# A change to a kernel

A Trainium2 kernel in Tile. Each change is traced through the code before it is run; then its result is given, and at the end why.

## The reference

~~~python
import math
import jax, jax.numpy as jnp
from jax import lax
import numpy as np
D_MODEL = 2048
BATCH = 1
SEQ = 1024
DEPTH = 1
D_MIX = D_MODEL
POOL_WIDTH = D_MIX // 2
SSM_WIDTH = D_MIX - POOL_WIDTH
POOL_WINDOWS = (2, 4, 8, 16)
N_POOL_GROUPS = len(POOL_WINDOWS)
POOL_GROUP = POOL_WIDTH // N_POOL_GROUPS
SSM_GROUP = 16
N_SSM_GROUPS = SSM_WIDTH // SSM_GROUP
SSM_STATE = 64
PLE_DIM = 256
EPS = 1e-6
DT_MIN = 1e-3
DT_MAX = 1e-1
A_RE_MAX = -1e-4
kernel_name = "hybrid_pool_s5_parallel_heads"
def rmsnorm(x, gain):
    x32 = x.astype(jnp.float32)
    y = x32 * lax.rsqrt(jnp.mean(x32 * x32, axis=-1, keepdims=True) + EPS)
    return (y * gain.astype(jnp.float32)).astype(x.dtype)
def pool_mixer(u, w_pool, pool_scale):
    B, L, _ = u.shape
    ug = u.astype(jnp.float32).reshape(B, L, N_POOL_GROUPS, POOL_GROUP)
    t = jnp.arange(L)
    outs = []
    for g, w in enumerate(POOL_WINDOWS):
        v = ug[:, :, g]
        cs = jnp.cumsum(v, axis=1)
        lagged = jnp.pad(cs, ((0, 0), (w, 0), (0, 0)))[:, :L]
        count = jnp.minimum(t + 1, w).astype(jnp.float32)[None, :, None]
        outs.append((cs - lagged) / count - v)
    pooled = jnp.stack(outs, axis=2)
    mixed = jnp.einsum('blgc,gcd->blgd', pooled, w_pool.astype(jnp.float32))
    out = mixed.reshape(B, L, POOL_WIDTH) * pool_scale.astype(jnp.float32)
    return out.astype(u.dtype)
def _scan_combine(e1, e2):
    ar1, ai1, br1, bi1 = e1
    ar2, ai2, br2, bi2 = e2
    ar = ar2 * ar1 - ai2 * ai1
    ai = ar2 * ai1 + ai2 * ar1
    br = ar2 * br1 - ai2 * bi1 + br2
    bi = ar2 * bi1 + ai2 * br1 + bi2
    return (ar, ai, br, bi)
def ssm_mixer(u, a_re, a_im, log_dt, b_re, b_im, c_re, c_im, d_skip, w_glu):
    B, L, _ = u.shape
    f32 = jnp.float32
    u32 = u.astype(f32).reshape(B, L, N_SSM_GROUPS, SSM_GROUP)
    lam_re = jnp.minimum(a_re.astype(f32), A_RE_MAX)
    lam_im = a_im.astype(f32)
    dt = jnp.exp(log_dt.astype(f32))[:, None]
    mag = jnp.exp(lam_re * dt)
    ang = lam_im * dt
    ab_re = mag * jnp.cos(ang)
    ab_im = mag * jnp.sin(ang)
    den = lam_re * lam_re + lam_im * lam_im
    n_re = ab_re - 1.0
    n_im = ab_im
    q_re = (n_re * lam_re + n_im * lam_im) / den
    q_im = (n_im * lam_re - n_re * lam_im) / den
    br = b_re.astype(f32)
    bi = b_im.astype(f32)
    bb_re = q_re[..., None] * br - q_im[..., None] * bi
    bb_im = q_re[..., None] * bi + q_im[..., None] * br
    bu_re = jnp.einsum('blgc,gnc->blgn', u32, bb_re)
    bu_im = jnp.einsum('blgc,gnc->blgn', u32, bb_im)
    shp = (1, L, N_SSM_GROUPS, SSM_STATE)
    a_re_t = jnp.broadcast_to(ab_re[None, None], shp)
    a_im_t = jnp.broadcast_to(ab_im[None, None], shp)
    _, _, s_re, s_im = lax.associative_scan(
        _scan_combine, (a_re_t, a_im_t, bu_re, bu_im), axis=1)
    y = (jnp.einsum('blgn,gcn->blgc', s_re, c_re.astype(f32))
         - jnp.einsum('blgn,gcn->blgc', s_im, c_im.astype(f32))
         + d_skip.astype(f32).reshape(N_SSM_GROUPS, SSM_GROUP) * u32)
    y = y.reshape(B, L, SSM_WIDTH)
    g = jax.nn.gelu(y)
    hg = g @ w_glu.astype(f32)
    out = hg[..., :SSM_WIDTH] * jax.nn.sigmoid(hg[..., SSM_WIDTH:])
    return out.astype(u.dtype)
def setup_inputs(seed: int = 0) -> dict:
    key = jax.random.key(seed)
    ks = jax.random.split(key, 20)
    f32 = jnp.float32
    n = lambda k, shape, s: jax.random.normal(k, shape, f32) * s
    x = jax.random.normal(ks[0], (BATCH, SEQ, D_MODEL), f32)
    p = jax.random.normal(ks[1], (DEPTH, BATCH, SEQ, PLE_DIM), f32)
    norm_gain = 1.0 + n(ks[2], (DEPTH, D_MODEL), 0.02)
    w_in = n(ks[3], (DEPTH, D_MODEL, 2 * D_MIX), D_MODEL ** -0.5)
    w_pool = n(ks[4], (DEPTH, N_POOL_GROUPS, POOL_GROUP, POOL_GROUP), POOL_GROUP ** -0.5)
    pool_scale = 1.0 + n(ks[5], (DEPTH, POOL_WIDTH), 0.02)
    a_re = -0.5 + n(ks[6], (DEPTH, N_SSM_GROUPS, SSM_STATE), 0.01)
    a_im = (math.pi * jnp.arange(SSM_STATE, dtype=f32))[None, None, :] + n(
        ks[7], (DEPTH, N_SSM_GROUPS, SSM_STATE), 0.01)
    log_dt = jax.random.uniform(ks[8], (DEPTH, N_SSM_GROUPS), f32,
                                math.log(DT_MIN), math.log(DT_MAX))
    b_scale = (2.0 * SSM_GROUP) ** -0.5
    b_re = n(ks[9], (DEPTH, N_SSM_GROUPS, SSM_STATE, SSM_GROUP), b_scale)
    b_im = n(ks[10], (DEPTH, N_SSM_GROUPS, SSM_STATE, SSM_GROUP), b_scale)
    c_scale = SSM_STATE ** -0.5
    c_re = n(ks[11], (DEPTH, N_SSM_GROUPS, SSM_GROUP, SSM_STATE), c_scale)
    c_im = n(ks[12], (DEPTH, N_SSM_GROUPS, SSM_GROUP, SSM_STATE), c_scale)
    d_skip = n(ks[13], (DEPTH, SSM_WIDTH), 1.0)
    w_glu = n(ks[14], (DEPTH, SSM_WIDTH, 2 * SSM_WIDTH), SSM_WIDTH ** -0.5)
    w_out = n(ks[15], (DEPTH, D_MIX, D_MODEL), D_MIX ** -0.5)
    w_ple = n(ks[16], (DEPTH, PLE_DIM, D_MODEL), PLE_DIM ** -0.5)
    w_ple_gate = n(ks[17], (DEPTH, D_MODEL, D_MODEL), D_MODEL ** -0.5)
    final_gain = 1.0 + n(ks[18], (D_MODEL,), 0.02)
    return {"x": x, "p": p, "norm_gain": norm_gain, "w_in": w_in, "w_pool": w_pool,
            "pool_scale": pool_scale, "a_re": a_re, "a_im": a_im, "log_dt": log_dt,
            "b_re": b_re, "b_im": b_im, "c_re": c_re, "c_im": c_im, "d_skip": d_skip,
            "w_glu": w_glu, "w_out": w_out, "w_ple": w_ple, "w_ple_gate": w_ple_gate,
            "final_gain": final_gain}
def reference(x, p, norm_gain, w_in, w_pool, pool_scale, a_re, a_im, log_dt, b_re, b_im,
              c_re, c_im, d_skip, w_glu, w_out, w_ple, w_ple_gate, final_gain):
    h = x
    for i in range(DEPTH):
        hn = rmsnorm(h, norm_gain[i])
        proj = hn @ w_in[i]
        pool_in = proj[..., :POOL_WIDTH]
        pool_gate = proj[..., POOL_WIDTH:2 * POOL_WIDTH]
        ssm_in = proj[..., 2 * POOL_WIDTH:2 * POOL_WIDTH + SSM_WIDTH]
        ssm_gate = proj[..., 2 * POOL_WIDTH + SSM_WIDTH:]
        ya = pool_mixer(pool_in, w_pool[i], pool_scale[i]) * jax.nn.silu(pool_gate)
        yb = ssm_mixer(ssm_in, a_re[i], a_im[i], log_dt[i], b_re[i], b_im[i],
                       c_re[i], c_im[i], d_skip[i], w_glu[i]) * jax.nn.silu(ssm_gate)
        h = h + jnp.concatenate([ya, yb], axis=-1) @ w_out[i]
        h = h + (p[i] @ w_ple[i]) * jax.nn.sigmoid(h @ w_ple_gate[i])
    return rmsnorm(h, final_gain)
_drawn_inputs = setup_inputs
def setup_inputs(seed=0):
    import zlib
    import numpy as np
    out = dict(_drawn_inputs(seed))
    spreads = {}
    factors = {'norm_gain': 5.666,
     'pool_scale': 22.026,
     'a_re': 64.0,
     'a_im': 41.92,
     'log_dt': 42.184,
     'b_re': 58.896,
     'b_im': 58.88,
     'c_re': 59.28,
     'c_im': 58.264,
     'final_gain': 8.054,
     'p': 7.946,
     'w_ple': 7.938,
     'w_ple_gate': 8.0}
    for name, (base, spread) in spreads.items():
        noise = np.random.default_rng([zlib.crc32(name.encode()), seed]).standard_normal(out[name].shape)
        drawn = base * np.exp(spread * noise) if base else spread * noise
        out[name] = __import__('jax').numpy.asarray(drawn.astype(out[name].dtype))
    for name, factor in factors.items():
        out[name] = (out[name] * factor).astype(out[name].dtype)
    return out
~~~

## The kernel

This version passes the check below. Parts that the changes do not touch are left out, as marked.

~~~python
from contextlib import ExitStack
import concourse.bass as bass
import concourse.tile as tile
from concourse import mybir
from concourse._compat import with_exitstack
from concourse.masks import make_identity
F32 = mybir.dt.float32
F32R = mybir.dt.float32r
I32 = mybir.dt.int32
AF = mybir.ActivationFunctionType
ALU = mybir.AluOpType
PSUM = bass.MemoryType.PSUM
DRAM = bass.MemoryType.DRAM
P = 128
L = 1024
HT = 512
D = 2048
KD = D // P
W = 1024
# ... lines 20 to 24 left out
NC = L // T
# ... lines 26 to 31 left out
X0, X1, X2 = 4, 6, 12
NW = 6
@with_exitstack
def hybrid_trunk(ctx: ExitStack, tc: tile.TileContext, x, p, norm_gain, w_in, w_pool, pool_scale,
# ... lines 36 to 38 left out
    sp = nc.sync
# ... lines 40 to 60 left out
    dr = ctx.enter_context(tc.tile_pool(name="dr", bufs=1, space=DRAM))
    ctx.enter_context(tc.manual_schedule())
    xT_d = dr.tile([D, L], F32, name="xT_d")
    u_d = dr.tile([W, T, NC], F32, name="u_d")
    g_d = dr.tile([W, T, NC], F32, name="g_d")
    sg_d = dr.tile([W, L], F32, name="sg_d")
    pg_d = dr.tile([W, L], F32, name="pg_d")
    ya_d = dr.tile([W, L], F32, name="ya_d")
    yb_d = dr.tile([W, L], F32, name="yb_d")
    cm_d = dr.tile([5, 4, 4 * P, HT], F32, name="cm_d")
    e_d = dr.tile([3 * HT, L], F32, name="e_d")
    en_d = dr.tile([L, HT], F32, name="en_d")
    ps_d = dr.tile([3 * HT, L], F32, name="ps_d")
    wl_d = dr.tile([D, HT], F32, name="wl_d")
    z_d = dr.tile([3 * HT, L], F32, name="z_d")
    gq_d = dr.tile([W, L], F32, name="gq_d")
# ... lines 77 to 79 left out
    def st(dt=F32, shape=(P, HT), name="st"):
        return st_p.tile(list(shape), dt, tag="st", name=name)
    def slot(name):
        return s_p.tile([P, 2, HT], F32R, tag="S", name=name)
    def aux(name="aux"):
        return aux_p.tile([P, HT], F32, tag="aux", name=name)
    def f(ap):
        return ap.bitcast(F32)
    def tt(eng, o, a, b, op):
        eng.tensor_tensor(out=o, in0=a, in1=b, op=op)
    def ts(eng, o, a, s1, op0, s2=None, op1=None):
        if op1 is None:
            eng.tensor_scalar(out=o, in0=a, scalar1=s1, scalar2=None, op0=op0)
        else:
            eng.tensor_scalar(out=o, in0=a, scalar1=s1, scalar2=s2, op0=op0, op1=op1)
# ... lines 95 to 124 left out
    rstd = cst.tile([P, L], F32, tag="rs", name="rstd")
# ... lines 126 to 128 left out
    steps = []
    def chunk(ap, nk):
        chunks.append({"ap": ap, "nk": nk, "raw": None, "last": None})
        return len(chunks) - 1
    def step(ch, kk, mats, pre=(), post=()):
        chunks[ch]["last"] = len(steps)
        steps.append({"ch": ch, "kk": kk, "mats": mats, "pre": list(pre), "post": list(post),
                      "w": None, "nw": 1, "dur": 1.28 * len(mats)})
    def wide_step(ch, mats, post=()):
        if ch is not None:
            chunks[ch]["last"] = len(steps)
        steps.append({"ch": ch, "kk": None, "mats": mats, "pre": [], "post": list(post),
                      "w": None, "nw": 0 if ch is None else 2, "dur": 0.64 * len(mats)})
    acts = {}
    banks = {}
# ... lines 144 to 149 stand in the diff
        for e in list(late):
            e[0] -= 1
            if e[0] < 0 or every:
                late.remove(e)
                sp.dma_start(out=e[1], in_=e[2])
    def load(c):
        ch = chunks[c]
        ch["raw"] = r_p.tile([P, 4, P], F32, tag="raw", name="raw")
        o = ch["raw"][:, 0:ch["nk"]]
        if len(ch["ap"].shape) == 2:
            o = o.rearrange("p a c -> p (a c)")
        sp.dma_start(out=o, in_=ch["ap"])
    def split(s):
        sd = steps[s]
        if sd["ch"] is None and sd["kk"] is None:
            return
        if sd["kk"] == "s":
# ... lines 167 to 170 left out
            tt(dve, w[1], src, f(w[0]), ALU.subtract)
# ... lines 172 to 180 left out
        tt(dve, w[:, 1], raw, f(w[:, 0]), ALU.subtract)
        sd["w"] = w
    def split_wide(raw):
# ... lines 184 to 186 left out
        tt(dve, lo, raw, f(hi), ALU.subtract)
        return hi, lo
    def run_mats(s):
        sd = steps[s]
        w = sd["w"]
        if sd["kk"] == "s":
            key, new, slab, prod, stop = sd["mats"]
# ... lines 194 to 196 left out
            for kp in range(4):
                a = acts[slab, prod, kp]
                for wi, ai in ((0, 0), (0, 1), (1, 0)):
                    pe.matmul(out=banks[key], lhsT=w[wi][:, kp], rhs=a[:, ai],
# ... lines 201 to 203 left out
        if sd["kk"] is None:
            for key, new, ak, cols, wk, start, stop, *part in sd["mats"]:
                part = part[0] if part else slice(0, HT)
# ... lines 207 to 210 left out
                for j, (ai, b) in enumerate(((0, hi), (0, lo), (1, hi))):
                    pe.matmul(out=banks[key][:, part], lhsT=a[:, ai, cols], rhs=b[:, part],
                              start=start and j == 0, stop=stop and j == 2)
            return
        for key, ks, start, stop in sd["mats"]:
            if start:
                banks[key] = mm_p.tile([P, HT], F32, tag="mm", name="mm")
        for i in range(2):
            for j, (wi, ai) in enumerate(((0, 0), (0, 1), (1, 0))):
# ... lines 220 to 229 left out
                return
            load(c)
            state["load"] += 1
    def emit(s):
        emit_loads()
        emit_stores()
        while (state["split"] <= min(s + SA, len(steps) - 1)
               and sum(d["nw"] for d in steps[s:state["split"] + 1]) <= NW):
            ch = steps[state["split"]]["ch"]
            if ch is not None and ch >= state["load"]:
                emit_loads()
                if ch >= state["load"]:
                    break
            split(state["split"])
            state["split"] += 1
# ... lines 245 to 250 stand in the diff
                    bg.remove(g)
            clock[1] += 2.56
        run_mats(s)
        clock[0] += sd["dur"]
        for fn in sd["post"]:
            fn()
        sd["w"] = None
    def block(wap, ks, halves, akey, bkey, post):
        n = len(ks)
        for c0 in range(0, n, 4):
            nk = min(4, n - c0)
            ch = chunk(wap[:, c0:c0 + nk], nk)
            for kk in range(0, nk, 2):
                k = c0 + kk
                mats = [((bkey, h), [(akey(ks[k + i]), h) for i in range(2)], k == 0, k + 2 == n)
# ... lines 266 to 268 left out
    def mm():
        return mm_p.tile([P, HT], F32, tag="mm", name="mm")
    PRODS = ("11", "12", "s2", "s3", "s1", "s4", "22")
    def unit_load(u, w, ks, c1, c2):
        u["raw"] = q_p.tile([P, 2, 4, 2, 256], F32, tag="Q", name="wq")
        for kh in range(2):
            k0 = ks + 4 * kh
            if c2 == c1 + 256:
                sp.dma_start(out=u["raw"][:, kh].rearrange("p k n c -> p k (n c)"),
                             in_=w[:, k0:k0 + 4, c1:c1 + 512])
            else:
                for n, c in enumerate((c1, c2)):
                    sp.dma_start(out=u["raw"][:, kh, :, n], in_=w[:, k0:k0 + 4, c:c + 256])
    def unit(u, name, slab, post):
        def quad(kh, n):
            return u["raw"][:, kh, :, n]
        def sums(i):
            if i == 2:
                u["t3"] = s_p.tile([P, 4, 256], F32, tag="S", name="t3")
                tt(dve, u["t3"], quad(1, 1), quad(0, 1), ALU.subtract)
            elif i == 3:
                tt(dve, quad(0, 1), quad(0, 1), quad(0, 0), ALU.subtract)
            elif i == 4:
                tt(dve, quad(0, 0), quad(0, 0), u["t3"], ALU.add)
            elif i == 8:
                tt(dve, quad(1, 0), quad(1, 0), quad(0, 0), ALU.subtract)
        wq = {"11": lambda: quad(0, 0), "12": lambda: quad(1, 0), "s2": lambda: quad(0, 0),
              "s3": lambda: u["t3"], "s1": lambda: quad(0, 1), "s4": lambda: quad(1, 1),
              "22": lambda: quad(1, 0)}
        bank = {"11": "a", "12": "f", "s2": "a", "s3": "e", "s1": "a", "s4": "a", "22": "e"}
        new = {"11": mm, "12": mm, "s3": aux}
        s0 = len(steps)
        for i, prod in enumerate(PRODS):
            for b in range(2):
                def src(prod=prod, b=b, i=2 * i + b):
                    sums(i)
                    return wq[prod]()[:, :, b * P:(b + 1) * P]
                steps.append({"ch": None, "kk": "s", "src": src, "pre": [], "w": None, "nw": 2,
                              "mats": ((name, bank[prod], b), new.get(prod), slab, prod, None),
                              "post": [lambda prod=prod, b=b: post(prod, b)], "dur": 2.72})
        return s0
    cmt = {}
    def pair(src, i, h):
        return src[i * P:(i + 1) * P, h * HT:(h + 1) * HT]
    def sums_load(j, src, kp, pr_):
        q = [s_p.tile([P, 2, HT], F32, tag="S", name="cq") for _ in range(2)]
        cmt["q", j, kp] = q
# ... lines 316 to 331 stand in the diff
            i = cm_d[j, int(prod[1]) - 1, kp * P:(kp + 1) * P]
        else:
            i = pair(src, pr_[int(prod[1]) - 1], int(prod[0]) - 1)
        sp.dma_start(out=f(sl[:, 1]), in_=i)
    def comb_split(slab, j, prod, kp):
        sl = cmt.pop((j, prod, kp))
        acts[slab, prod, kp] = sl
        act.copy(out=sl[:, 0], in_=f(sl[:, 1]))
        tt(dve, sl[:, 1], f(sl[:, 1]), f(sl[:, 0]), ALU.subtract)
    xq = {}
    def x_load(h, j, half=None):
        def ld(o, c, n):
            sp.dma_start(out=o, in_=x[h * HT:(h + 1) * HT, c:c + n].rearrange(
                "(t q) c -> q t c", q=P))
        if h and j == 7:
            xq[h, j] = [st(name="xl").rearrange("p (t c) -> p t c", t=4) for _ in range(2)]
# ... lines 348 to 362 left out
    def x_proc(h, j, ds=(0, 1)):
        for d in ds:
            xr = xq[h, j][d]
            k = 2 * j + d
            b = aux()
# ... lines 368 to 374 left out
            stt(sl[:, 1], xt, parT[:, k:k + 1], f(sl[:, 0]), ALU.mult, ALU.subtract)
            store(xT_d[k * P:(k + 1) * P, h * HT:(h + 1) * HT], xt, 2)
    def x_sq(h, j):
        junk = st(name="junk")
        xr = xq.pop((h, j))
# ... lines 380 to 385 left out
        w = xq.pop(("w", h, j))
# ... lines 387 to 398 left out
    def x_rstd_b(h):
        b = aux()
        dg = xq.pop(("dg", h))
# ... lines 402 to 407 left out
    def u_post(mb):
        def post(h):
            o = st(name="u")
            b = banks.pop((("u", mb), h))
            tt(dve, o.rearrange("p (t k) -> p k t", t=T), b.rearrange("p (k t) -> p k t", t=T),
               rs(h).rearrange("p (k t) -> p k t", t=T), ALU.mult)
            store(u_d[mb * P:(mb + 1) * P, :, h * 64:(h + 1) * 64],
# ... lines 415 to 417 left out
    def gate_post(nm, mb, dst):
        def post(h):
            b = banks.pop(((nm, mb), h))
# ... lines 421 to 424 left out
            if h:
                for i in range(2):
                    s, b = held.pop(0)
                    tt(dve, s, s, b, ALU.mult)
                    store(dst[mb * P:(mb + 1) * P, i * HT:(i + 1) * HT], s, 2)
# ... lines 430 to 435 left out
    def u_raw(mb):
        o = xq["u", mb] = st(name="u")
        dve.tensor_copy(out=o.rearrange("p (t k) -> p t k", t=T),
                        in_=banks.pop((("u", mb), 0)).rearrange("p (k t) -> p t k", t=T))
    def u_scale(mb):
        o = xq.pop(("u", mb))
        ov = o.rearrange("p (t k) -> p t k", t=T)
        tt(dve, ov, ov, rs(0).rearrange("p (k t) -> p t k", t=T), ALU.mult)
        store(u_d[mb * P:(mb + 1) * P, :, 0:64], ov)
    NH = 4
    first = {}
    for h in range(2):
        for c0 in range(0, KD, 4):
# ... lines 449 to 455 left out
            for kk, mb in chs:
                k = c0 + kk
                first.setdefault((h, k // 2), len(steps))
                last = k + 2 == KD
                step(*chs[kk, mb], [((("u", mb), h), [(("hn", k), h), (("hn", k + 1), h)],
                                     k == 0, last)],
                     post=[lambda mb=mb, h=h: u_post(mb)(h) if h else u_raw(mb)] if last else ())
    for (h, j), at in first.items():
        at = max(1, at - X1)
        if h or j:
            steps[at]["pre"].append(lambda h=h, j=j: x_proc(h, j))
        steps[at + 1 if h else 3 + 20 * j // 7]["pre"].append(lambda h=h, j=j: x_sq(h, j))
        if h or j >= X0:
            steps[max(1, at - X2)]["pre"].append(lambda h=h, j=j: x_load(h, j))
    for h in range(2):
        at = first[h, 7] - 4
        steps[at]["pre"].append(lambda h=h: x_rstd_a(h))
# ... lines 473 to 479 stand in the diff
    def wait(n):
        for _ in range(n):
            yield
    def both(*gens):
        gens = list(gens)
        while gens:
            gens = [g for g in gens if next(g, "end") != "end"]
            yield
    def ss_prep():
        qa = q_p.tile([P, 4096], F32, tag="Q", name="qa")
        qb = q_p.tile([P, 4096], F32, tag="Q", name="qb")
        PR = qa[:, 0:576].rearrange("p (i g) -> p i g", i=9)
        PI = qa[:, 576:1152].rearrange("p (i g) -> p i g", i=9)
        tmp = qa[:, 1152:2176].rearrange("p (i g) -> p i g", i=16)
        big = qa[:, 2176:3200]
# ... lines 495 to 501 left out
        for j in range(2):
            sp.dma_start(out=nav[:, 0, j], in_=a_re[0])
            sp.dma_start(out=nav[:, 1, j], in_=a_im[0])
        sp.dma_start(out=tmp[:, 0], in_=log_dt[0].partition_broadcast(P))
        nb = qb[0:64, 0:2048].rearrange("g (q c) -> g q c", c=C)
        for r, src in enumerate((b_re, b_im)):
            sp.dma_start(out=qb[0:64, r * 1024:(r + 1) * 1024],
                         in_=src[0].rearrange("g n c -> g (n c)"))
        yield from wait(NAW)
        b = aux()
# ... lines 512 to 514 left out
        LR, LI, DT, MG, AN, K_, R_, E_, S_, CO, QR, QI, X1, X2 = (tmp[:, i] for i in range(1, 15))
        ts(dve, LR, b[:, 0:64], A_RE_MAX, ALU.min)
        dve.tensor_copy(out=LI, in_=b[:, 64:128])
        def exp(o, a):
            ts(pool, R_, a, -87.0, ALU.max, 88.0, ALU.min)
            ts(pool, K_, R_, 1.4426950408889634, ALU.mult, MAGIC, ALU.add)
            ts(pool, K_, K_, MAGIC, ALU.subtract)
# ... lines 522 to 533 left out
        tt(pool, X1, LR, LR, ALU.mult)
        tt(pool, X2, LI, LI, ALU.mult)
        tt(pool, X1, X1, X2, ALU.add)
        exp(DT, tmp[:, 0])
        yield from wait(4)
        for j in range(2):
            b = aux()
# ... lines 541 to 547 left out
            yield
        dve.reciprocal(out=X1, in_=X1)
        tt(pool, X2, LR, DT, ALU.mult)
        exp(MG, X2)
        yield from wait(4)
        tt(pool, AN, LI, DT, ALU.mult)
        ts(pool, K_, AN, 0.15915494309189535, ALU.mult, MAGIC, ALU.add)
        ts(pool, K_, K_, MAGIC, ALU.subtract)
# ... lines 556 to 559 left out
        yield from wait(2)
# ... lines 561 to 572 left out
        tt(pool, QR, QR, X1, ALU.mult)
        tt(pool, QI, PI[:, 7], LR, ALU.mult)
        tt(pool, X2, E_, LI, ALU.mult)
        tt(pool, QI, QI, X2, ALU.subtract)
        tt(pool, QI, QI, X1, ALU.mult)
        for lo, n in ((7, 1), (6, 2), (4, 4)):
# ... lines 579 to 585 left out
            tt(pool, PR[:, dst], PR[:, dst], o1, ALU.subtract)
# ... lines 587 to 596 left out
        tt(pool, AR2, AR2, tA, ALU.subtract)
# ... lines 598 to 604 left out
        ts(pool, X1, QI, sgn[:, 0:1], ALU.mult)
        ts(pool, X2, QR, sgn[:, 1:2], ALU.mult)
        tt(pool, pr["M1"], b1, bc(QR), ALU.mult)
        tt(pool, bt, b2, bc(X1), ALU.mult)
# ... lines 609 to 612 left out
        yield from wait(13)
# ... lines 614 to 616 left out
        yield
# ... lines 618 to 620 left out
        return v[:, i0:i0 + T, g0:g0 + 4].rearrange("p i g -> p g i").unsqueeze(3).to_broadcast(
            [P, 4, T, C])
    def bi4(v, g0):
        return v[:, g0:g0 + 4].unsqueeze(3).to_broadcast([P, 4, C, T])
    def pi4(v, g0):
        return v[:, g0:g0 + 4].unsqueeze(2).to_broadcast([P, 4, C, T])
    def ss_b():
        prev = None
        for g0 in range(0, G + 4, 4):
            cur = None
            if g0 < G:
                m = st(name="m")
                w = st(name="mw")
                mv = m.rearrange("p (g c i) -> p g c i", g=4, i=T)
                wv = w.rearrange("p (g c i) -> p g c i", g=4, i=T)
                tt(dve, mv, bi4(pr["M1"], g0), pi4(pr["PRt"], g0), ALU.mult)
# ... lines 637 to 642 stand in the diff
                for i in range(4):
                    pe.transpose(b[:, i * P:(i + 1) * P], m[:, i * P:(i + 1) * P], ident)
                o = st(name="bo")
# ... lines 646 to 652 stand in the diff
        pool.memset(z[0:1, 0:P], 0.0)
        sp.dma_start(out=K_d[G * C * P:].unsqueeze(0), in_=z[0:1, 0:P])
        cr = c_re[0].rearrange("g c n -> (g c) n")
        ci = c_im[0].rearrange("g c n -> (g c) n")
        prev = None
        for q in range(5):
            cur = None
            if q < 4:
                cn = st(name="cn")
                for j in range(2):
                    rows = slice((2 * q + j) * P, (2 * q + j + 1) * P)
                    for i, s in enumerate((cr, ci, cr)):
                        sp.dma_start(out=cn[:, j * 192 + i * 64:j * 192 + (i + 1) * 64],
                                     in_=s[rows])
                cur = q, cn
            if prev:
                qp, cn = prev
                b = aux()
# ... lines 671 to 680 left out
            yield
            yield
# ... lines 683 to 685 left out
        for g0 in range(0, G + 12, 4):
# ... lines 687 to 696 left out
            if bank:
# ... lines 698 to 705 left out
                for i in range(4):
                    o = K_d[(gp + i) * C * P:(gp + i + 1) * C * P]
                    store(o.rearrange("(c m) -> c m", m=P),
                          ks[i * C:(i + 1) * C, i * P:(i + 1) * P], i // 2)
                del ks
            yield
            if parts:
                gp, hi, lo = parts
                b = aux()
# ... lines 715 to 721 left out
            if made and made[0] % 16 == 0:
# ... lines 723 to 725 left out
                tt(dve, mp[:, :, 1], mq, f(mp[:, :, 0]), ALU.subtract)
            if made:
# ... lines 728 to 730 left out
                tt(dve, lo, m, f(hi), ALU.subtract)
                act.copy(out=o.rearrange("p (g c i) -> p g i c", g=4, i=T),
                         in_=m.rearrange("p (g i c) -> p g i c", g=4, i=T))
                store(L_d[:, gp:gp + 4], o.rearrange("p (g m) -> p g m", g=4))
# ... lines 735 to 737 left out
            yield from wait(LW)
    V = {}
    def u_rows(dst, g0):
        sp.dma_start(out=dst.rearrange("p (g k) -> p g k", g=4),
                     in_=u_d.rearrange("(g c) t k -> (c t) g k", c=C)[:, g0:g0 + 4])
    def ss_v():
# ... lines 744 to 746 left out
        def ld(g0):
            if g0 < G:
                bt = st(name="vb")
                ut = st(name="vu")
                sp.dma_start(out=bt.rearrange("p (g m) -> p g m", g=4), in_=B_d[:, g0:g0 + 4])
# ... lines 752 to 754 left out
        yield
        ld(4)
        yield
        for g0 in range(0, G, 4):
            ld(g0 + 8)
            bt, ut = tiles.pop(g0)
            b = aux()
# ... lines 762 to 776 left out
            yield
# ... lines 778 to 783 left out
        tt(eng, t2.rearrange(a, r=2), sw, ai.rearrange(a, r=2), ALU.mult)
# ... lines 785 to 792 left out
    def ss_scan():
        for j in range(8):
            v = V[j // 4][:, (j % 4) * 16:(j % 4) * 16 + 16]
            bulk(v[:, 1::2], v[:, 0::2])
            yield
            if j % 2:
                yield
        yield
        for k in range(3, NC, 2):
# ... lines 802 to 814 left out
            if k % 4 == 3:
                yield
            if k % 16 == 15:
                yield
        yield
    def ss_y():
        tiles = {}
        def ld(g0):
# ... lines 823 to 826 left out
            sp.dma_start(out=ttl.rearrange("p (g m) -> p g m", g=4),
# ... lines 828 to 830 left out
            sp.dma_start(out=lt.rearrange("p (g m) -> p g m", g=4), in_=L_d[:, g0:g0 + 4])
# ... lines 832 to 862 left out
        yield
        mask_t(0)
        ld(4)
        yield
        shift(0)
        yield
        c0 = 1.5957691216057308
        for g0 in range(0, G, 4):
            lt, ttl, ut, sv = tiles.pop(g0)
            b = aux()
# ... lines 873 to 885 left out
            store(g_d.rearrange("(g c) t k -> (c t) g k", c=C)[:, g0:g0 + 4],
                  q.rearrange("p (g k) -> p g k", g=4))
            del q
            yield
            mask_t(g0 + 4)
            ld(g0 + 8)
            if g0 % 8 == 0:
                yield
    bg_ssm = [1]
    def ssm():
        yield from ss_prep()
        yield from both(ss_b(), ss_l())
        yield
        yield from ss_v()
        y = ss_y()
        for i, _ in enumerate(ss_scan()):
            if i in (31, 34):
                next(y)
            yield
        yield from y
        bg_ssm.clear()
    steps[S0]["pre"].append(lambda: bg.append(ssm()))
    for mb in range(KW):
        block(in_cols(24 + mb), ALLK, (0, 1), hn_key, ("sg", mb), gate_post("sg", mb, sg_d))
    for mb in range(KW):
        block(in_cols(8 + mb), ALLK, (0, 1), hn_key, ("pg", mb), gate_post("pg", mb, pg_d))
    pw_t = {}
    def pool_start(gi):
        pw_t["f", gi] = q_p.tile([P, 4, L], F32, tag="Q", name="pf")
    def v_post(mb):
        def post(h):
            if ("f", mb // 2) not in pw_t:
                pool_start(mb // 2)
            b = banks.pop((("pi", mb), h))
# ... lines 920 to 922 left out
    def pool_win(gi, m):
# ... lines 924 to 929 left out
        while sh < w:
            dst = ft[:, 2 + i % 2]
            tt(dve, dst[:, sh:], src[:, sh:], src[:, :L - sh], ALU.add)
# ... lines 933 to 936 left out
            if sh < w:
                yield
        dst = ft[:, 2 + i % 2]
        tt(dve, dst[:, 0:w], src[:, 0:w], inv[:, 0:w], ALU.mult)
        tt(dve, dst[:, 0:w], dst[:, 0:w], v[:, 0:w], ALU.subtract)
        yield
        for a, b in ((w, HT), (HT, L)):
            stt(dst[:, a:b], src[:, a:b], 1.0 / w, v[:, a:b], ALU.mult, ALU.subtract)
            if b < L:
                yield
        if m == 0:
            pw_t["r", gi] = q_p.tile([P, 2, 2, L], F32R, tag="Q", name="pd")
        o = pw_t["r", gi]
        for h in range(2):
            act.copy(out=o[:, m, 0, h * HT:(h + 1) * HT], in_=dst[:, h * HT:(h + 1) * HT])
            tt(dve, o[:, m, 1, h * HT:(h + 1) * HT], dst[:, h * HT:(h + 1) * HT],
               f(o[:, m, 0, h * HT:(h + 1) * HT]), ALU.subtract)
            acts[("pd", 2 * gi + m), h] = o[:, m, :, h * HT:(h + 1) * HT]
            yield
    pgt = {}
    def pg_load(mb):
        for h in range(2):
            pgt[mb, h] = st(name="pgt")
            sp.dma_start(out=pgt[mb, h], in_=pg_d[mb * P:(mb + 1) * P, h * HT:(h + 1) * HT])
    def ya_post(mb):
        def post(h):
            b = banks.pop((("pm", mb), h))
            g = pgt.pop((mb, h))
            stt(g, b, parT[:, 16 + mb:17 + mb], g, ALU.mult, ALU.mult)
            store(ya_d[mb * P:(mb + 1) * P, h * HT:(h + 1) * HT], g)
        return post
    def in_block(mb, halves=(0, 1)):
# ... lines 969 to 971 left out
    def pool_mm(gi):
        for m in range(2):
# ... lines 974 to 977 left out
            steps[s0 - 1]["pre"].append(lambda mb=mb: pg_load(mb))
# ... lines 979 to 995 left out
    ygt = {}
    def g_load(kp, h):
        for i in range(2):
            t = ygt["r", i] = st(name="gt")
            sp.dma_start(out=t.rearrange("p (t k) -> p t k", t=T),
                         in_=g_d[(kp + 4 * i) * P:(kp + 4 * i + 1) * P, :, h * 64:(h + 1) * 64])
    def g_turn(kp, h):
        assert not bg_ssm
        for i in range(2):
            t = ygt.pop(("r", i)).rearrange("p (t k) -> p t k", t=T)[:, ::-1]
            q = ygt["q", h, i] = st(name="gq")
            act.copy(out=q.rearrange("p (k t) -> p k t", t=T), in_=t.rearrange("p t k -> p k t"))
            if (h, i) != (1, 0):
                store(pair(gq_d, kp + 4 * i, h), q, 0)
        if h:
            s1 = ygt["s1"] = st(name="cs")
            tt(dve, s1, ygt["q", 1, 0], ygt["q", 1, 1], ALU.add)
            del ygt["q", 1, 1]
            return
        s1, a11, a12, a21 = ygt.pop("s1"), *(ygt.pop(("q", *k)) for k in ((0, 0), (0, 1), (1, 0)))
        s2, s4 = (st(name="cs") for _ in range(2))
        tt(dve, s2, s1, a11, ALU.subtract)
        tt(dve, a21, a11, a21, ALU.subtract)
        tt(dve, s4, a12, s2, ALU.subtract)
        for i, t in enumerate((s1, s2, a21, s4)):
            store(cm_d[2, i, kp * P:(kp + 1) * P], t, 1)
    def sg_load(mb, h):
        ygt["sg", mb, h] = st(name="sgt")
        sp.dma_start(out=ygt["sg", mb, h], in_=pair(sg_d, mb, h))
    def glu_post(j):
        def post(prod, b):
            name = ("g", j)
            mb = 2 * j + b
            if prod in ("11", "s2", "s3"):
                k = {"11": ("a", 0, "a"), "s2": ("a", 1, "a"), "s3": ("b", 1, "e")}[prod]
                t = ygt[k[0], mb, k[1]] = st(name="t" + k[0])
                act.copy(out=t, in_=banks[name, k[2], b])
            elif prod == "12":
                t = ygt["a", mb, 0]
                tt(dve, t, banks[name, "f", b], t, ALU.add)
                tt(dve, t, t, ygt.pop(("sg", mb, 0)), ALU.mult)
            elif prod == "s1":
# ... lines 1038 to 1050 stand in the diff
                tt(dve, t, t, ygt.pop(("b", mb, 1)), ALU.mult)
                store(pair(yb_d, mb, 1), t)
        return post
    hl = {}
    def p_load(k, h):
        hl["p", k, h] = st(name="pl")
        sp.dma_start(out=hl["p", k, h].rearrange("q (t c) -> q t c", t=4),
                     in_=p[h * HT:(h + 1) * HT, k * P:(k + 1) * P].rearrange(
                         "(t q) c -> q t c", q=P))
    def p_proc(k, h):
        t = hl.pop(("p", k, h))
        b = aux()
        for i in range(4):
            pe.transpose(b[:, i * P:(i + 1) * P], t[:, i * P:(i + 1) * P], ident)
        sl = slot("p")
        acts[("p", k), h] = sl
        act.copy(out=sl[:, 0], in_=b)
        tt(dve, sl[:, 1], b, f(sl[:, 0]), ALU.subtract)
    def e_post(m):
        def post(h):
            t = st(name="et")
            act.copy(out=t, in_=banks.pop((("em", m), h)))
            store(pair(e_d, m, h), t)
        return post
    def en_post(h, tb):
        t = st(name="et")
        act.copy(out=t, in_=banks.pop(("en", h, tb)))
        store(en_d[h * HT + tb * P:h * HT + (tb + 1) * P], t)
    def tok(tb):
        return slice(tb * P, (tb + 1) * P)
    def p_key(k):
        return ("p", k)
    assert len(steps) == i_last1
    for m in range(12):
        if m == 8:
            pool_mm(1)
        block(w_ple[:, :, m * P:(m + 1) * P], [0, 1], (0, 1), p_key, ("em", m), e_post(m))
# ... lines 1088 to 1094 stand in the diff
        steps[i_last0 - 6 + 3 * i]["pre"].append(lambda i=i: p_load(i % 2, i // 2))
        steps[i_last0 + 1 + 3 * i]["pre"].append(lambda i=i: p_proc(i % 2, i // 2))
    i_glu = len(steps)
    gu = []
    for j in range(4):
        u = {}
        s0 = unit(u, ("g", j), ("g", 0), glu_post(j))
        gu.append((u, s0))
        for b in range(2):
            for at, h in ((1, 0), (7, 1)):
                steps[s0 + at + b]["pre"].append(lambda mb=2 * j + b, h=h: sg_load(mb, h))
    for i, at in enumerate((i_glu - 6, i_glu - 1, gu[1][1] + 2, gu[2][1] + 2)):
        steps[at]["pre"].append(lambda u=gu[i][0], i=i: unit_load(
            u, w_glu, 0, 256 * i, W + 256 * i))
    for i in range(8):
        at = i_g + 5 * i
        steps[at]["pre"].append(lambda i=i: g_load(i // 2, 1 - i % 2))
        steps[at + 3]["pre"].append(lambda i=i: g_turn(i // 2, 1 - i % 2))
    ot = {}
    def o_post(n, cg):
        def post(prod, b):
            name = ("o", n, cg)
            def add(c, h, t):
                pool.dma_start(out=pair(xT_d, 4 * cg + 2 * c + b, h), in_=t, accum_op=ALU.add)
            if n and cg < 3:
                k, c, h, last = {
                    "11": ("a", 0, 0, 0), "12": ("f", 0, 0, 1), "s2": ("a", 0, 1, 0),
                    "s3": ("e", 1, 1, 0), "s1": ("a", 1, 1, 1), "s4": ("a", 1, 0, 1),
                    "22": ("e", 0, 1, 1)}[prod]
                mb = 4 * cg + 2 * c + b
                t = zt["s", mb, h]
                tt(dve, t, banks[name, k, b], t, ALU.add)
                if last:
                    del zt["s", mb, h]
                    store(pair(xT_d, mb, h), t)
                    store(pair(z_d, mb, h), t, 2)
                return
            if prod in ("11", "s2", "s3", "s4"):
                k, c, h = {"11": ("a", 0, 0), "s2": ("a", 0, 1), "s3": ("e", 1, 1),
                           "s4": ("a", 1, 0)}[prod]
                t = ot[c, h, b] = st(name="ot")
                act.copy(out=t, in_=banks[name, k, b])
                if prod == "s4":
                    add(c, h, ot.pop((c, h, b)))
                return
            k, c, h = {"12": ("f", 0, 0), "s1": ("a", 1, 1), "22": ("e", 0, 1)}[prod]
            t = ot.pop((c, h, b))
            tt(dve, t, banks[name, k, b], t, ALU.add)
            add(c, h, t)
        return post
    units = []
    for n in range(2):
        for cg in range(4):
            u = {}
            s0 = unit(u, ("o", n, cg), ("y", n), o_post(n, cg))
            units.append((u, s0))
    i_c = units[0][1]
    zt = {}
    def z_load(src, mb, h, key):
        zt[key, mb, h] = st(name="z" + key)
        sp.dma_start(out=zt[key, mb, h], in_=pair(src, mb, h))
    def gate_out(n, mb, h, t):
        if n == 0:
# ... lines 1158 to 1165 stand in the diff
            k, c, h, first, last = {
                "11": ("a", 0, 0, 1, 0), "12": ("f", 0, 0, 0, 1), "s2": ("a", 0, 1, 1, 0),
                "s3": ("e", 1, 1, 1, 0), "s1": ("a", 1, 1, 0, 1), "s4": ("a", 1, 0, 1, 1),
                "22": ("e", 0, 1, 0, 1)}[prod]
            mb = 4 * cg + 2 * c + b
            if first and n == 0:
                t = zt["s", mb, h] = st(name="zs")
                act.copy(out=t, in_=banks[name, k, b])
            else:
                t = zt["s", mb, h]
                tt(dve, t, banks[name, k, b], t, ALU.add)
            if last:
                gate_out(n, mb, h, zt.pop(("s", mb, h)))
        return post
    for n in range(2):
        for cg in range(3):
# ... lines 1182 to 1184 left out
            if n:
                for at, c, h, key in ((0, 0, 0, "s"), (2, 0, 0, "e"), (4, 0, 1, "s"),
                                      (6, 1, 1, "s"), (8, 1, 1, "e"), (10, 1, 0, "s"),
                                      (11, 1, 0, "e"), (12, 0, 1, "e")):
                    for b in range(2):
                        steps[s0 + at + b - 2]["pre"].append(
                            lambda mb=4 * cg + 2 * c + b, h=h, key=key: z_load(
                                ps_d if key == "s" else e_d, mb, h, key))
    for cg in range(3):
        for at, c, h in ((0, 0, 0), (4, 0, 1), (6, 1, 1), (10, 1, 0)):
            for b in range(2):
                steps[units[4 + cg][1] + at + b - 3]["pre"].append(
                    lambda mb=4 * cg + 2 * c + b, h=h: z_load(xT_d, mb, h, "s"))
    i_d = len(steps)
    for i, (u, s0) in enumerate(units):
        at = (units[i - 1] if i else gu[3])[1] + 2
        ul = ((w_out, 8 * (i // 4), 512 * (i % 4)) if i < 8 else
              (w_ple_gate, 8 * ((i - 8) // 3), 512 * ((i - 8) % 3)))
        steps[at]["pre"].append(lambda u=u, ul=ul: unit_load(u, *ul, ul[2] + 256))
    prs = [(kp, kp + 4) for kp in range(4)]
    srcs = {0: ya_d, 1: yb_d, 2: gq_d, 3: xT_d[0:W], 4: xT_d[W:]}
    for j, s0, d in ((0, gu[1][1], 6), (1, i_c, 7), (3, units[6][1] - 3, 4), (4, units[8][1], 6)):
# ... lines 1207 to 1213 stand in the diff
        for i, prod in enumerate(PRODS):
            for kp in range(4):
                n = 4 * i + kp
                if s0 is not None:
                    at = s0 + 2 * i + 4 + kp // 2
                elif n < 12:
                    at = i_last0 + 5 + n
                else:
# ... lines 1222 to 1228 stand in the diff
    NB = L // P
    GW = HT
    def fg_load():
        t = cst.tile([P, L], F32, tag="rs", name="fg")
        sp.dma_start(out=t, in_=final_gain[0:L].partition_broadcast(P))
        t2 = s_p.tile([P, 2, GW], F32, tag="S", name="fg")
        fin["fg"] = [t[:, 0:GW], t[:, GW:], t2[:, 0], t2[:, 1]]
        for i in range(2):
            sp.dma_start(out=fin["fg"][2 + i],
                         in_=final_gain[L + i * GW:L + (i + 1) * GW].partition_broadcast(P))
    def wl_load(k):
        fin["wl", k] = slot("wl")
        sp.dma_start(out=f(fin["wl", k][:, 1]), in_=wl_d[k * P:(k + 1) * P])
    def wl_split(k):
        sl = fin.pop(("wl", k))
        acts["wl", k] = sl[:, 0], sl[:, 1]
        act.copy(out=sl[:, 0], in_=f(sl[:, 1]))
        tt(dve, sl[:, 1], f(sl[:, 1]), f(sl[:, 0]), ALU.subtract)
    def rows4(src, g, tb):
        return src[4 * g * P:4 * (g + 1) * P, tok(tb)].rearrange("(k q) t -> q k t", q=P)
    def h_load(tb, g):
        fin["h", tb, g] = slot("h")
        sp.dma_start(out=f(fin["h", tb, g][:, 1]).rearrange("p (k t) -> p k t", k=4),
                     in_=rows4(xT_d, g, tb))
    def h_split(tb, g):
        sl = fin.pop(("h", tb, g))
# ... lines 1255 to 1257 left out
        tt(dve, sl[:, 1], f(sl[:, 1]), f(sl[:, 0]), ALU.subtract)
    def zn_load(tb, g):
# ... lines 1260 to 1264 left out
        sp.dma_start(out=fin["z", tb, g].rearrange("p (k t) -> p k t", k=4),
                     in_=rows4(xT_d if g == 3 else z_d, g, tb))
    def en_load(tb):
        fin["en", tb] = st(name="en")
        sp.dma_start(out=fin["en", tb], in_=en_d[tok(tb)])
# ... lines 1270 to 1275 left out
    def z_turn(tb, g):
        z = fin.pop(("z", tb, g))
        b = aux("bk")
# ... lines 1279 to 1284 left out
        tt(dve, nat(tb)[:, g * GW:(g + 1) * GW], b, fin["fg"][g], ALU.mult)
    def join(tb, part=slice(0, GW)):
        if part.start == 0:
            fin["s", tb] = st(name="sig")
        s = fin["s", tb][:, part]
        act.activation(out=s, in_=banks.pop(("dg", tb, part.start))[:, part], func=AF.Sigmoid)
        tt(dve, s, s, fin["en", tb][:, part], ALU.mult)
        o = nat(tb)[:, 3 * GW + part.start:3 * GW + part.stop]
        tt(dve, o, fin["hb", tb][:, part], s, ALU.add)
        c = 3 + part.start // 256
        act.activation(out=s, in_=o, func=AF.Square, accum_out=sq_of(tb)[:, c:c + 1])
    def final(tb):
# ... lines 1297 to 1301 left out
        o = n[:, 3 * GW:]
        stt(o, o, r, fin["fg"][3], ALU.mult, ALU.mult)
        act.activation(out=n[:, 0:2 * GW], in_=n[:, 0:2 * GW], func=AF.Identity, scale=r)
        o = n[:, 2 * GW:3 * GW]
        ts(dve, o, o, r, ALU.mult)
        store(out[tok(tb)], n)
    def last_part(i):
        tb = NB - 1
        join(tb, slice(i * 256, (i + 1) * 256))
        n = nat(tb)
        r = o4[:, 1, 3:4]
        if i == 0:
            dve.tensor_reduce(out=r, in_=sq_of(tb)[:, 0:4], axis=mybir.AxisListType.X, op=ALU.add)
            ts(dve, r, r, 1.0 / D, ALU.mult, EPS, ALU.add)
            return
        stt(r, sq_of(tb)[:, 4:5], 1.0 / D, r, ALU.mult, ALU.add)
        tt(pool, r, r, mhalf[:, 0:1], ALU.pow)
        for c in (2, 0, 1, 3):
            o = n[:, c * GW:(c + 1) * GW]
            if c == 2:
                ts(dve, o, o, r, ALU.mult)
            elif c == 3:
# ... lines 1324 to 1330 stand in the diff
        for part in ([slice(0, HT)] if tb < NB - 1 else [slice(0, 256), slice(256, HT)]):
            for c0 in range(0, KD, 4):
                wide_step(None, [(("dg", tb, part.start), mm, ("h", tb, c0 + i), slice(0, P),
                                  ("wl", c0 + i), c0 + i == 0, c0 + i == KD - 1, part)
                                 for i in range(4)])
            steps[-1]["post"].append((lambda tb=tb: join(tb)) if tb < NB - 1 else
                                     (lambda i=part.start // 256: last_part(i)))
    s_l = units[-1][1]
    for k in range(KD):
        at = s_l + 4 + 2 * (k // 4) + k % 4 // 2
        steps[at]["pre"].append(lambda k=k: wl_load(k))
        steps[at + 3]["pre"].append(lambda k=k: wl_split(k))
        steps[i_wl + 2 * k]["pre"].append(lambda k=k: sp.dma_start(
            out=wl_d[k * P:(k + 1) * P], in_=w_ple_gate[:, k, 3 * GW:]))
    steps[s_l - 8]["pre"].append(fg_load)
    for tb in range(NB):
        for g in range(4):
            at = s_l + 2 + g // 2 if tb == 0 else i_t[0] + g - 1 if tb == 1 else i_t[tb - 2] + g
            steps[at]["pre"].append(lambda tb=tb, g=g: h_load(tb, g))
            at = max(at + 3, i_t[tb - 1] + g) if tb else s_l + 6 + g
            steps[at]["pre"].append(lambda tb=tb, g=g: h_split(tb, g))
# ... lines 1352 to 1357 left out
            if tb == 0 and g != 2:
                steps[s_l + 8 + 2 * ((g + 1) % 4)]["pre"].append(lambda g=g: zn_load(0, g))
            else:
                steps[at - 3]["pre"].append(lambda tb=tb, g=g: zn_load(tb, g))
            steps[at]["pre"].append(lambda tb=tb, g=g: z_turn(tb, g))
        steps[i_t[tb]]["pre"].append(lambda tb=tb: en_load(tb))
        if tb < NB - 1:
            steps[i_t[tb + 1] + 2]["pre"].append(lambda tb=tb: final(tb))
# ... lines 1366 to 1370 left out
    sp.dma_start(out=par, in_=norm_gain[0].rearrange("(k p) -> k p", p=P))
# ... lines 1372 to 1375 left out
    sp.dma_start(out=dsk, in_=d_skip[0].rearrange("(k p) -> k p", p=64))
    sp.dma_start(out=psc, in_=pool_scale[0].rearrange("(k p) -> k p", p=P))
    for j in range(2, X0):
        x_load(0, j)
    b0 = aux()
# ... lines 1381 to 1386 left out
    def rest():
        b0 = aux()
# ... lines 1389 to 1392 left out
        b1 = aux()
# ... lines 1394 to 1397 left out
    steps[8]["pre"].append(rest)
# ... lines 1399 to 1405 left out
def kernel(**inputs):
# ... lines 1407 to 1418 left out
    for i, (shape, dtype) in enumerate(_OUTS):
# ... lines 1420 to 1426 left out
~~~

## The check

Each version is built for the chip and then run in the instruction-level simulator with its race detector on. The run must end, and the outputs must be finite and agree with the reference within bounds. A version can fail by a data race, a semaphore race, a deadlock, NaN or inf, wrong values, a read of memory that it has not written, or a refusal by the build. The simulator fills memory that was never written with NaN and refuses most reads of bytes that still belong to an earlier tile. Tile gives a tile its slot at its first write; tiles of one tag take their slots in the order in which the code first writes them, while other ready work may be reordered; a deadlock over slots is found when the kernel is built.

## Change 1, to the kernel above

~~~diff
--- before.py
+++ after.py
@@ -144,6 +144,7 @@
     bg = []
     clock = [0.0, 0.0]
     late = []
+    next_step = []
     def store(o, i, n=1):
         late.append([n, o, i])
     def emit_stores(every=False):
@@ -245,6 +246,9 @@
         sd = steps[s]
         for fn in sd["pre"]:
             fn()
+        for fn in next_step:
+            fn()
+        next_step.clear()
         while clock[1] <= clock[0]:
             for g in list(bg):
                 if next(g, "end") == "end":
@@ -316,16 +320,22 @@
         for h in range(2):
             for i in range(2):
                 sp.dma_start(out=q[h][:, i], in_=pair(src, pr_[i], h))
-    def sums_make(j, kp):
-        q = cmt.pop(("q", j, kp))
-        a11, a12, a21, a22 = q[0][:, 0], q[0][:, 1], q[1][:, 0], q[1][:, 1]
-        s1 = st(name="cs")
-        tt(dve, s1, a21, a22, ALU.add)
-        tt(dve, a21, a11, a21, ALU.subtract)
+    def sums_make(j, kp, part):
+        def out(i, t):
+            store(cm_d[j, i, kp * P:(kp + 1) * P], t, 2)
+        if part == 0:
+            q = cmt["q", j, kp]
+            s1 = cmt["s1", j, kp] = st(name="cs")
+            tt(dve, s1, q[1][:, 0], q[1][:, 1], ALU.add)
+            tt(dve, q[1][:, 0], q[0][:, 0], q[1][:, 0], ALU.subtract)
+            out(2, q[1][:, 0])
+            return
+        q, s1 = cmt.pop(("q", j, kp)), cmt.pop(("s1", j, kp))
+        a11, a12 = q[0][:, 0], q[0][:, 1]
         tt(dve, a11, s1, a11, ALU.subtract)
         tt(dve, a12, a12, a11, ALU.subtract)
-        for i, t in enumerate((s1, a11, a21, a12)):
-            store(cm_d[j, i, kp * P:(kp + 1) * P], t, 2)
+        for i, t in ((0, s1), (1, a11), (3, a12)):
+            out(i, t)
     def comb_load(j, src, prod, kp, pr_):
         sl = cmt[j, prod, kp] = slot("cb")
         if prod[0] == "s":
@@ -473,7 +483,7 @@
         steps[at + (2 if h else 3)]["pre"].append(lambda h=h: x_rstd_d(h))
         steps[at + (4 if h else 6)]["pre"].append(lambda h=h: x_rstd_b(h))
     for mb in range(NH):
-        steps[max(first[1, 0], first[0, 7] - X1 + 8) + mb]["pre"].append(lambda mb=mb: u_scale(mb))
+        steps[max(first[1, 0], first[0, 7] - X1 + 8) + 4 * mb]["pre"].append(lambda mb=mb: u_scale(mb))
     for mb in range(NH, KW):
         block(in_cols(16 + mb), ALLK, (0, 1), hn_key, ("u", mb), u_post(mb))
     pr = {}
@@ -637,6 +647,7 @@
                 tt(dve, wv, bi4(pr["M2"], g0), pi4(pr["PIt"], g0), ALU.mult)
                 tt(dve, m, m, w, ALU.subtract)
                 cur = g0, m
+            yield
             if prev:
                 gp, m = prev
                 b = aux()
@@ -646,7 +657,6 @@
                 act.copy(out=o, in_=b)
                 store(B_d[:, gp:gp + 4], o.rearrange("p (g m) -> p g m", g=4))
             prev = cur
-            yield
             yield
     def ss_l():
         z = st(name="z")
@@ -1038,13 +1048,15 @@
                 t = ygt["b", mb, 1]
                 tt(dve, t, banks[name, "a", b], t, ALU.add)
                 act.activation(out=t, in_=t, func=AF.Sigmoid)
-                tt(dve, t, t, ygt.pop(("sg", mb, 1)), ALU.mult)
+                next_step.append(lambda: tt(dve, t, t, ygt.pop(("sg", mb, 1)), ALU.mult))
             elif prod == "s4":
                 s = st(name="sb")
                 act.activation(out=s, in_=banks[name, "a", b], func=AF.Sigmoid)
-                t = ygt.pop(("a", mb, 0))
-                tt(dve, t, t, s, ALU.mult)
-                store(pair(yb_d, mb, 0), t)
+                def gated():
+                    t = ygt.pop(("a", mb, 0))
+                    tt(dve, t, t, s, ALU.mult)
+                    store(pair(yb_d, mb, 0), t)
+                next_step.append(gated)
             elif prod == "22":
                 t = ygt.pop(("a", mb, 1))
                 tt(dve, t, banks[name, "e", b], t, ALU.add)
@@ -1088,7 +1100,7 @@
     for h in range(2):
         for k in range(2):
             wide_step(chunk(w_ple[:, k, 3 * HT:], 4),
-                      [(("en", h, tb), mm, (("p", k), h), tok(tb), None, k == 0, k == 1)
+                      [(("en", h, tb), aux if tb // 2 else mm, (("p", k), h), tok(tb), None, k == 0, k == 1)
                        for tb in range(4)],
                       post=[lambda tb=tb, h=h: en_post(h, tb) for tb in range(4)] if k else ())
     for i in range(4):
@@ -1158,8 +1170,10 @@
             store(pair(ps_d, mb, h), t)
             return
         act.activation(out=t, in_=t, func=AF.Sigmoid)
-        tt(dve, t, t, zt.pop(("e", mb, h)), ALU.mult)
-        pool.dma_start(out=pair(z_d, mb, h), in_=t, accum_op=ALU.add)
+        def gated():
+            tt(dve, t, t, zt.pop(("e", mb, h)), ALU.mult)
+            pool.dma_start(out=pair(z_d, mb, h), in_=t, accum_op=ALU.add)
+        next_step.append(gated)
     def n_post(n, cg):
         def post(prod, b):
             name = ("n", n, cg)
@@ -1207,7 +1221,9 @@
         for kp in range(4):
             at = s0 + 4 + d * kp
             steps[at]["pre"].append(lambda j=j, kp=kp: sums_load(j, srcs[j], kp, prs[kp]))
-            steps[at + 5]["pre"].append(lambda j=j, kp=kp: sums_make(j, kp))
+            for part in range(2):
+                steps[at + 5 + (part if (j, kp) != (3, 3) else 0)]["pre"].append(
+                    lambda j=j, kp=kp, part=part: sums_make(j, kp, part))
     slabs = {0: ("y", 0), 1: ("y", 1), 2: ("g", 0), 3: ("h", 0), 4: ("h", 1)}
     for j, s0 in ((0, gu[3][1]), (1, units[3][1]), (2, None), (3, units[7][1]),
                   (4, units[10][1])):
@@ -1222,7 +1238,7 @@
                     at = i_last1 + 2 + (n - 12)
                 steps[at - 2]["pre"].append(lambda j=j, prod=prod, kp=kp: comb_load(
                     j, srcs[j], prod, kp, prs[kp]))
-                steps[at + (j == 2)]["pre"].append(lambda j=j, prod=prod, kp=kp: comb_split(
+                steps[at + 3]["pre"].append(lambda j=j, prod=prod, kp=kp: comb_split(
                     slabs[j], j, prod, kp))
     fin = {}
     o4 = cst.tile([P, 2, 4], F32, name="o4")
@@ -1324,7 +1340,8 @@
                 stt(o, o, r, fin["fg"][3], ALU.mult, ALU.mult)
             else:
                 act.activation(out=o, in_=o, func=AF.Identity, scale=r)
-            sp.dma_start(out=out[L - P:, c * GW:(c + 1) * GW], in_=o)
+            q = act if c < 2 else sp
+            q.dma_start(out=out[L - P:, c * GW:(c + 1) * GW], in_=o)
     i_t = []
     for tb in range(NB):
         i_t.append(len(steps))
~~~

### Trace

1. The diff, hunk by hunk.
 - `next_step = []`: a Python list of deferred emissions. `emit` runs it after a step's `pre`, then clears it.
 - `sums_make` is split into parts 0 and 1. It touches the S tag (`cq`), the st tag (`cs`) and `cm_d`.
 - `u_scale` is spaced by 4 steps: st tiles and `u_d`.
 - `ss_b`: one yield moves ahead of `if prev:`. It touches st tiles `m`.
 - `glu_post`: the multiplies of `s1` and `s4` and the `yb_d` store are deferred.
 - `en` banks: tb 2 and 3 move from tag mm to tag aux.
 - `gate_out`: the multiply and the accumulating DMA into `z_d` are deferred.
 - `sums_make` scheduling: part 1 comes one step later, except at (3,3).
 - `comb_split`: moved from `at + (j == 2)` to `at + 3`.
 - `last_part`: columns c=0,1 leave through the `act` queue.

2. Do the deferred closures bind the right names? `t`, `mb`, `s` and `h` belong to one call of `post` or `gate_out`. In `s1` nothing rebinds `t` afterwards, and `gated` in `s4` has its own `t`. `fn` appends nothing while the list is iterated, and `next_step.clear()` follows. Is the last entry flushed? The last `gate_out` comes at step 13 of the last unit, and the `dg` wide steps follow it, so it is.

3. GLU order. PRODS gives `s1` steps 8, 9, `s4` steps 10, 11 and `22` steps 12, 13. The `s1` multiply now runs in steps 9, 10. `22` pops `("b", mb, 1)` in the posts of 12, 13, after it. `s4` of b=1 runs its multiply in step 12. Its store has n=1, so `late` counts 1, 0, -1 and issues it two steps later, at step 14, which is i_c for the last unit. The first `yb_d` read is `sums_load(1, ...)` at `i_c + 4`, and it takes rows 0 and 4; rows 3 and 7 come at i_c+25. Every store is traced before its load.

4. `sums_make`: aliasing. The old order was s1=a21+a22, a21=a11-a21, a11=s1-a11, a12=a12-a11. Part 0 does the first two and part 1 the last two; a11 is unmodified until part 1. Stored indices are 2→a21, 0→s1, 1→a11, 3→a12, as before. `cmt["q",...]` is read in part 0 and popped in part 1; at (3,3) both parts are appended to one step in order.

5. Are the `cm_d` stores traced before `comb_load`? With n=2 a store issues three steps after it is queued. Take j=3, relative to units[6]: loads at 1, 5, 9, 13, and part 1 at 7, 11, 15, with (3,3) at 18. Its store issues at 21, in `emit_stores`, before `pre`. `s2`, kp=3 has at = 14+4+4+1 = 23, so it loads at 21, after the store. With part 1 at 19 the store would have come at 22, too late; the `(j, kp) != (3, 3)` test closes that. For kp=2 the store issues at 18 and its load is at 20+1 = 21. For j=0, from gu[1]: part 1 at 28, store 31, first dependent kp=3 load at 28+7 = 35. For j=4 the same numbers hold from units[8]. For j=1: part 1 at i_c+31, store at 34, load at i_c+42+7.

6. S slots. The pool's size is left out, so peaks before and after are compared. The slab in use holds 28, two overlapping `cq` pairs hold 4, and `t3` holds 1: 33 already occur with j=1 or j=0. For j=3 after the change, step 9: kp0's q[0] is stored only at 10, while q[1] was stored at 9 by `emit_stores`, ahead of the load. So 1+2+2 = 5 `cq` tiles are live. Is `t3` live too? NW=6 and nw=2 allow splits only up to s+2. Unit 6's `t3` is last read by the split of step 7, at step 5; unit 7's is written by the split of step 16, at step 14. At 9 and 13 the count is 28+5 = 33. At 14 `emit_stores` first issues kp1's last store, then the split makes `t3`: 28+4+1 = 33. At 16 the new comb slots follow the reads of product `11`, in steps 14 and 15. The peak does not rise.

7. `comb_split` three steps later. For j=0 the latest split of product i is gu[3]+2i+5+3 = +2i+8; the unit needs it at +14+2i. j=1, 3, 4 match. For j=2 the last at is i_last1+17, so the split is at i_last1+20. The 12 `em` blocks, one step each, alone give 12 steps before `i_glu`, and the unit needs product `22` only at `i_glu` + 12, so at i_last1+24 or later. The slots were taken at the load, so no new slot is held.

8. `en` in aux: same shape and type as an mm tile, and one PSUM bank each. Two aux tiles live at once must fit: a unit already keeps two `e` banks from `s3` to `22`. `en_post` pops and copies both before h=1 makes its own, and the GLU `s3` comes later. `g_turn` asserts that the SSM background, another aux user, has ended. Four mm users drop to two.

9. `z_d`. The accumulate now comes in the step after the post, behind its `pre`. `zn_load(0, 0)` and `(0, 1)` at s_l+10 and +12 read rows of cg 0 and 1, finished by s_l. For g=2, token block 0 needs h=0; its last product is `s4`, b=1, at s_l+11, so the accumulate is traced at s_l+12 after `pre`. `zn_load(0, 2)` is at `at - 3`; the line that sets `at` is left out. A load at exactly s_l+12 would miss one accumulate; nothing printed places it there. For h=1, `22` ends at s_l+13, deferred to s_l+14, and tokens of h=1 start at tb=4.

10. st slots: `gated` holds `t`, `s` or `e` one more step, `ss_b` keeps the previous `m` over one more yield beside `ss_l`, and `u_scale` holds three `u` tiles longer. A too-small count could deadlock, if a load on `sp` waited for a slot that only a later `sp` instruction, or work that depends on one, frees. The buffer count is left out. Around step 9 of an n=1 gate unit about nine are live: two s(0,1), two s(1,1), two e(1,1), two s(1,0), one e(1,0). That is moderate.

11. `ss_b` values: `m` is complete before the first yield, the previous tile is transposed after it, and `prev = cur` follows. Yields per trip stay two, so `both` and the SSM length are unchanged. `u_scale` finishes at +12 within 32 steps of h=1 and only writes `u_d` columns 0:64, which `ss_v` reads much later.

12. `q = act`: an SBUF-to-DRAM copy; the Trainium skill allows plain DMAs from the ACT queue as hardware-generated ones. The four column ranges are disjoint, and Tile orders each DMA after its producer.

13. Weighing: nothing printed fails. The riskiest new access is `cm_d[3, 1]` at kp=3, closed by the (3,3) exception together with `emit_stores` preceding `pre`. S slots stay at 33. What remains is the hidden st count (a deadlock) and, less likely, the hidden `at` of `zn_load(0, 2)`. The forecast is a pass.

Verdict before the run: it passes the check (chance of passing: 73 in 100).

### Result

The version passed the check.

## Why change 1 passed

A near version produced NaN or inf:

~~~text
NonfiniteError: cm_d_90 has 65536 nan elements, 100%
~~~

From that version to this one:

~~~diff
--- before.py
+++ after.py
@@ -1223,5 +1223,5 @@
             steps[at]["pre"].append(lambda j=j, kp=kp: sums_load(j, srcs[j], kp, prs[kp]))
             for part in range(2):
-                steps[at + 5 + part]["pre"].append(
+                steps[at + 5 + (part if (j, kp) != (3, 3) else 0)]["pre"].append(
                     lambda j=j, kp=kp, part=part: sums_make(j, kp, part))
     slabs = {0: ("y", 0), 1: ("y", 1), 2: ("g", 0), 3: ("h", 0), 4: ("h", 1)}
~~~

The place most easily broken is the relay of the `j` = 3 sums through `cm_d`. Count steps from the start of `units[6]`. `sums_load` for `kp` = 3 is at 1 + 12 = 13, so `at + 5` is 18. `store(..., 2)` puts the write in `late`, and `emit_stores` issues it three steps later, ahead of that step's `pre`. The first reader of sum index 1 is `s2`: with `s0` at 14, `at` is 14 + 4 + 4 + 1 = 23, and `steps[at - 2]` loads at 21.

In the passing version `(part if (j, kp) != (3, 3) else 0)` puts part 1 at 18, so the store issues at 21, just before the load. In the near version, `at + 5 + part` puts part 1 at 19 and the store at 22, after the load. The load is then traced against bytes nobody has written, which the simulator fills with NaN. The message's 65536 elements, 100% NaN, equal one 128 by 512 block; likely `cm_d[3, 1]` at `kp` = 3, since the message names only `cm_d_90`.

The rule comes from the code: a DRAM read must be emitted after its write.

On a chip. No chip run of this version is shown, and a pass in the simulator leaves that open.

The trace in hindsight. The forecast was right. Step 5 decided it: store at 21, load at 21, "too late" at 22, which is exactly the near version's failure. Its other counts hold on recounting: `j` = 0 stores at 31 against 35, `j` = 1 at 34 against 49, `j` = 4 at 31 against 35. Step 6's peak of 33 and step 10's nine live tiles also recount. Steps 9 and 10 left doubts on unprinted lines, the `at` of `zn_load(0, 2)` and the st slot count; step 8's aux count likewise. The pass settles these for the simulator: no deadlock and no wrong or unwritten read arose.

To carry over. When work that feeds a delayed DRAM store is moved by a step, count the store's emission step, delay included, against the emission step of its first reader for the tightest loop indices, and check the order of stores and `pre` within a step.
